# A change to a kernel

A Trainium2 kernel in Tile for eight cores. Each change is traced through the code before it is run; then its result is given, and at the end why.

## The inputs

From the reference program:

~~~python
D_MODEL = 1024
BATCH = 1
SEQ = 256
DEPTH = 2
D_CONV_A = 512
CONV_A_WIDTH = 3
D_CONV_B = 512
CONV_B_WIDTH = 31
N_HEADS = 16
HEAD_DIM = 64
D_ATTN = N_HEADS * HEAD_DIM
BLOCK_Q = 128
N_GROUPS = 4
EXPERTS_PER_GROUP = 8
N_EXPERTS = N_GROUPS * EXPERTS_PER_GROUP
TOP_K = 2
D_EXPERT = 512
ROW_CHUNK = 256
LN_EPS = 1e-5
DEEPNORM_ALPHA = (2 * DEPTH) ** 0.25
DEEPNORM_BETA = (8 * DEPTH) ** -0.25
N_EVEN = (DEPTH + 1) // 2
N_ODD = DEPTH // 2
D_IN_EVEN = 3 * D_CONV_A + 2 * D_CONV_B
D_MIX_EVEN = D_CONV_A + D_CONV_B
kernel_name = "hybrid_conv_stickbreak_hmoe_deepnorm"
~~~

The reference program's inputs, by name, type and shape, before any split over the cores:

~~~text
x: bfloat16 [1, 256, 1024]
even_w_in: bfloat16 [1, 1024, 2560]
even_conv_a: bfloat16 [1, 3, 512]
even_conv_b_w: bfloat16 [1, 31, 512]
even_conv_b_bias: bfloat16 [1, 512]
even_norm_b_g: bfloat16 [1, 512]
even_norm_b_b: bfloat16 [1, 512]
even_w_out: bfloat16 [1, 1024, 1024]
odd_w_qkv: bfloat16 [1, 1024, 3072]
odd_w_o: bfloat16 [1, 1024, 1024]
ln_mix_g: bfloat16 [2, 1024]
ln_mix_b: bfloat16 [2, 1024]
ln_ffn_g: bfloat16 [2, 1024]
ln_ffn_b: bfloat16 [2, 1024]
router_group_w: bfloat16 [2, 1024, 4]
router_group_b: bfloat16 [2, 4]
router_expert_w: bfloat16 [2, 1024, 32]
router_expert_b: bfloat16 [2, 32]
expert_w_up: bfloat16 [2, 32, 1024, 1024]
expert_w_down: bfloat16 [2, 32, 512, 1024]
~~~

## The kernel

This version passes the check below.

~~~python
import concourse.bass as bass
from concourse import mybir
AX = ("core_a", "core_b", "hbm")
BF = mybir.dt.bfloat16
F32 = mybir.dt.float32
U32 = mybir.dt.uint32
ALU = mybir.AluOpType
ACTF = mybir.ActivationFunctionType
ALPHA = 4.0 ** 0.25
EPS = 1e-5
C = 32
W = 256 - C
HOLD = {"rs1": 51, "ag1": 57, "w1": 81}
def input_shard_spec():
    return {
        "even_conv_a": (None, None, AX),
        "even_conv_b_w": (None, None, AX),
        "even_conv_b_bias": (None, AX),
        "even_norm_b_g": (None, AX),
        "even_norm_b_b": (None, AX),
        "odd_w_o": (None, AX, None),
        "expert_w_up": (None, AX, None, None),
        "expert_w_down": (None, AX, None, None),
    }
def kernel(tc, ins, outs):
    nc = tc.nc
    SYNC = mybir.DependencyInfo(mybir.DependencyClass.Sync, mybir.DependencyReason.DATA)
    G = [list(range(8))]
    V, S, P, T = nc.vector, nc.scalar, nc.gpsimd, nc.tensor
    import contextlib
    es = contextlib.ExitStack()
    with es:
        es.enter_context(tc.manual_schedule(engines={mybir.EngineType.Activation, mybir.EngineType.PE, mybir.EngineType.DVE, mybir.EngineType.SP}))
        cpool = es.enter_context(tc.sbuf_pool(name="cpool", bufs=1))
        wpool = es.enter_context(tc.sbuf_pool(name="wpool", bufs=12))
        xpool = es.enter_context(tc.sbuf_pool(name="xpool", bufs=2))
        psA = es.enter_context(tc.psum_pool(name="psA", bufs=4))
        psU = es.enter_context(tc.psum_pool(name="psU", bufs=2))
        psD = es.enter_context(tc.psum_pool(name="psD", bufs=2))
        def table(name):
            d = S.preload_act_table_set(name)
            tc.keep_in_program_order(d)
        def ct(shape, dt, name):
            return cpool.tile(shape, dt, name=name)
        def tmp(shape, dt, name):
            return xpool.tile(shape, dt, name=name, tag="t1k", bufs=6)
        def bank(kind, dt=F32):
            n = 512 if dt == F32 else 1024
            if kind == "A":
                return psA.tile([128, n], dt, name="bankA")
            if kind == "U":
                return psU.tile([128, n], dt, name="bankU")
            return psD.tile([128, n], dt, name="bankD")
        def warm(n, kind="D"):
            ps = bank(kind)
            for _ in range(n):
                T.matmul(ps[:], zer[:, 0:128], zer[:], start=True, stop=True)
        zer = ct([128, 512], BF, "zer")
        V.memset(zer[:], 0.0)
        identf = ct([128, 128], F32, "identf")
        P.memset(identf[:], 0.0)
        P.affine_select(out=identf[:], in_=identf[:], compare_op=ALU.not_equal, fill=1.0, base=0,
                        pattern=[[-1, 128]], channel_multiplier=1)
        identb = ct([128, 128], BF, "identb")
        V.tensor_copy(identb[:], identf[:])
        ones = ct([128, 128], BF, "ones")
        V.memset(ones[:], 1.0)
        umask = ct([128, 128], BF, "umask")
        P.affine_select(out=umask[:], in_=ones[:], compare_op=ALU.is_gt, fill=0.0, base=0,
                        pattern=[[1, 128]], channel_multiplier=-1)
        x = ins["x"][0]
        xb = cpool.tile([128, 2, 1024], BF, name="xb", tag="xb")
        prm = ct([37, 64], BF, "prm")
        nc.sync.dma_start(out=xb[:, 0, :], in_=x[0:128, :])
        nc.sync.dma_start(out=xb[:, 1, :], in_=x[128:256, :])
        nc.scalar.dma_start(out=prm[0:31, :], in_=ins["even_conv_b_w"][0])
        nc.scalar.dma_start(out=prm[31:34, :], in_=ins["even_conv_a"][0])
        nc.scalar.dma_start(out=prm[34:35, :], in_=ins["even_conv_b_bias"][:])
        nc.scalar.dma_start(out=prm[35:36, :], in_=ins["even_norm_b_g"][:])
        nc.scalar.dma_start(out=prm[36:37, :], in_=ins["even_norm_b_b"][:])
        table("silu_and_others")
        chunks = []
        def paced(out, in_, dist=4):
            d = nc.sync.dma_start(out=out, in_=in_)
            if len(chunks) >= dist:
                tc.add_manual_dep(d.ins, chunks[-dist].ins.name, SYNC, reason="pace")
            chunks.append(d)
        def hold(k, d):
            if k in HOLD:
                tc.add_manual_dep(chunks[HOLD[k]].ins, d.ins.name, SYNC, reason="hold")
        wup = {}
        wdn = {}
        def load_expert(l, e):
            src = ins["expert_w_up"][l, e].rearrange("(k p) n -> p k n", p=128)
            for hf in range(2):
                if (l, e, hf) == (0, 0, 0):
                    t = wfirst
                else:
                    t = wpool.tile([128, 4, 1024], BF, name="wch")
                for kk in range(4):
                    if (l, e, hf, kk) == (0, 0, 0, 0):
                        continue
                    paced(t[:, kk, :], src[:, 4 * hf + kk, :])
                wup[l, e, hf] = t
        def load_down(l, e):
            t = wpool.tile([128, 4, 1024], BF, name="wch")
            for kk in range(4):
                paced(t[:, kk, :], ins["expert_w_down"][l, e, 128 * kk:128 * kk + 128, :])
            wdn[l, e] = t
        def load_layer(l):
            for q in range(2):
                load_expert(l, 2 * q)
                load_expert(l, 2 * q + 1)
                load_down(l, 2 * q)
                load_down(l, 2 * q + 1)
        wfirst = wpool.tile([128, 4, 1024], BF, name="wch")
        paced(wfirst[:, 0, :], ins["expert_w_up"][0, 0, 0:128, :])
        pid = nc.sync.partition_id()
        pidv = nc.vector.partition_id()
        win = cpool.tile([128, 8, 7, 64], BF, name="win", tag="winq")
        win_src = ins["even_w_in"][0].rearrange("(k p) (s c) -> p k s c", p=128, c=512)
        for s, slot in ((4, 2), (3, 0), (1, 4), (2, 6), (0, 5)):
            nc.sync.dma_start(out=win[:, :, slot, :], in_=win_src[:, :, s, bass.ds(pid * 64, 64)])
        lnp = cpool.tile([4, 8, 256], BF, name="lnp", tag="lnp")
        for n, nm in enumerate(["ln_mix_g", "ln_mix_b", "ln_ffn_g", "ln_ffn_b"]):
            P.dma_start(out=lnp[:, 2 * n:2 * n + 2, :], in_=ins[nm].rearrange("l (j c) -> j l c", j=4))
        rgb = ct([8, 2, 128, 4], BF, "rgb")
        P.dma_start(out=rgb[:].rearrange("k l p n -> k l (p n)"), in_=ins["router_group_w"].rearrange("l (k p) n -> k l (p n)", p=128))
        reb = [wpool.tile([8, 128, 32], BF, name="wch") for l in range(2)]
        for l in range(2):
            P.dma_start(out=reb[l][:].rearrange("k p n -> k (p n)"), in_=ins["router_expert_w"][l].rearrange("(k p) n -> k (p n)", p=128))
        rbb = ct([1, 2, 36], BF, "rbb")
        P.dma_start(out=rbb[:, :, 0:4], in_=ins["router_group_b"][:, :].unsqueeze(0))
        P.dma_start(out=rbb[:, :, 4:36], in_=ins["router_expert_b"][:, :].unsqueeze(0))
        wout = ct([128, 1024], BF, "wout")
        wout_src = ins["even_w_out"][0].rearrange("(s r) n -> s r n", s=2)
        nc.sync.dma_start(out=wout[0:64, :], in_=wout_src[1, bass.ds(pid * 64, 64), :])
        nc.sync.dma_start(out=wout[64:128, :], in_=wout_src[0, bass.ds(pid * 64, 64), :])
        load_layer(0)
        wat = {}
        def load_attn():
            wqkv = cpool.tile([128, 8, 3, 128], BF, name="wqkv", tag="winq")
            wqkv_src = ins["odd_w_qkv"][0].rearrange("(k p) (s c) -> p k s c", p=128, c=1024)
            for s in range(3):
                paced(wqkv[:, :, s, :], wqkv_src[:, :, s, bass.ds(pid * 128, 128)])
            wo = ct([128, 1024], BF, "wo")
            paced(wo[:], ins["odd_w_o"][0])
            wat[0], wat[1] = wqkv, wo
        linc = ct([128, 128], BF, "linc")
        V.tensor_scalar(out=linc[:], in0=umask[:], scalar1=-1.0, scalar2=1.0, op0=ALU.mult, op1=ALU.add)
        mbig = ct([128, 128], BF, "mbig")
        V.tensor_scalar(out=mbig[:], in0=linc[:], scalar1=30000.0, scalar2=None, op0=ALU.mult)
        mneg = ct([128, 128], BF, "mneg")
        V.tensor_scalar(out=mneg[:], in0=linc[:], scalar1=-30000.0, scalar2=None, op0=ALU.mult)
        m16 = ct([128, 16], F32, "m16")
        V.tensor_reduce(out=m16[:], in_=identf[:].rearrange("p (r u) -> p u r", u=16), axis=mybir.AxisListType.X, op=ALU.add)
        sel = ct([128, 2, 32], BF, "sel")
        V.memset(sel[:], 0.0)
        for i in range(2):
            V.tensor_copy(sel[:, i, 16 * i:16 * i + 16], m16[:])
        m32 = ct([128, 32], F32, "m32")
        V.tensor_reduce(out=m32[:], in_=identf[:].rearrange("p (j t) -> p t j", t=32), axis=mybir.AxisListType.X, op=ALU.add)
        blk = ct([128, 1, 4, 32], F32, "blk")
        for n, sg in enumerate([1.0]):
            V.tensor_scalar(out=blk[:, n, :, :], in0=m32[:].unsqueeze(1).to_broadcast([128, 4, 32]),
                            scalar1=sg / 1024.0, scalar2=None, op0=ALU.mult)
        ej = ct([4, 4, 32], BF, "ej")
        V.tensor_copy(ej[:], identf[0:4, 0:4].unsqueeze(2).to_broadcast([4, 4, 32]))
        iotaC = ct([128, C], F32, "iotaC")
        P.iota(iotaC[:], pattern=[[1, C]], base=-1000, channel_multiplier=0, allow_small_or_imprecise_dtypes=True)
        iota32 = ct([32, 32], F32, "iota32")
        P.iota(iota32[:], pattern=[[1, 32]], base=0, channel_multiplier=0, allow_small_or_imprecise_dtypes=True)
        onef = ct([1, 32], F32, "onef")
        V.memset(onef[:], 1.0)
        mhalf = ct([128, 2], F32, "mhalf")
        V.memset(mhalf[:], -0.5)
        r_st = ct([128, 8, 4], F32, "r_st")
        r_rs = [[ct([128, 2, 512], BF, "r_rs%d%d" % (n, hf)) for hf in range(2)] for n in range(2)] * 2
        r_ag = [ct([128, 8, 256], BF, "r_ag%d" % n) for n in range(2)] * 2
        r_w = [ct([128, 2, 4], F32, "r_w%d" % n) for n in range(2)]
        allr = [r_st[:]] + [t[:] for t in r_rs[0] + r_rs[1] + r_ag[:2] + r_w]
        with tc.collective(replica_groups=G, shared_outs=allr, sems=16) as cc:
            nsem = [0]
            def xchg(dst, src, **kw):
                k = nsem[0]
                nsem[0] += 1
                inc = cc.remote_dma_broadcast_einops(dst, src, remote_sem=cc.sems[k], **kw)
                cc.wait_inc(cc.sems[k], inc, acquire=[dst])
            def rs(n, send, hf):
                xchg(r_rs[n][hf][:].rearrange("p i d -> p (i d)"), send[:].rearrange("p i d -> p (i d)"),
                     rearrange="R (S u) f -> S (R u) f", sizes={"u": 16})
            def ag(n, src):
                xchg(r_ag[n][:], src[:], repeat="R (q u) c -> S (R u) q c", sizes={"q": 8, "u": 16})
            def agt(xn):
                ps = bank("U", BF)
                for h in range(2):
                    T.transpose(ps[:, 128 * h:128 * h + 128], xn[:, 128 * h:128 * h + 128], identb[:])
                xnT = ct([128, 256], BF, "xnT")
                hold("ag1", V.tensor_copy(xnT[:], ps[:, 0:256]))
                xchg(r_ag[1][:], xnT[:], repeat="R p f -> S p R f")
            def sum_partials(n):
                ps = bank("U")
                for j in range(4):
                    for i in range(2):
                        T.matmul(ps[32 * j:32 * j + 32, 0:256], sel[:, i, :], r_rs[n][j // 2][:, i, 256 * (j % 2):256 * (j % 2) + 256],
                                 start=(i == 0), stop=(i == 1), tile_position=(0, 32 * j))
                return ps
            def deepnorm(ps, resid, gi, tag, last=False, l=None, w1=2):
                z = tmp([128, 256], F32, "z" + tag)
                st = ct([128, 2], F32, "st" + tag)
                V.scalar_tensor_tensor(out=z[:], in0=resid[:], scalar=ALPHA, in1=ps[:, 0:256], op0=ALU.mult, op1=ALU.add,
                                       accum_out=st[:, 0:1])
                junk = tmp([128, 256], F32, "jk" + tag)
                S.activation(out=junk[:], in_=z[:], func=ACTF.Square, accum_out=st[:, 1:2])
                if l is not None:
                    tp = bank("U")
                    for h in range(2):
                        T.transpose(tp[:, 128 * h:128 * h + 128], z[:, 128 * h:128 * h + 128], identf[:])
                    zt = tmp([128, 2, 128], F32, "zt" + tag)
                    S.copy(zt[:].rearrange("p h t -> p (h t)"), tp[:, 0:256])
                if l is None:
                    warm(w1)
                pst = bank("U")
                T.matmul(pst[:, 0:2], blk[:, 0].rearrange("p j t -> p (j t)"), st[:], start=True, stop=True)
                ms = ct([128, 2], F32, "ms" + tag)
                V.tensor_copy(ms[:], pst[:, 0:2])
                var = ct([128, 1], F32, "var" + tag)
                V.scalar_tensor_tensor(out=var[:], in0=ms[:, 0:1], scalar=ms[:, 0:1], in1=ms[:, 1:2], op0=ALU.mult, op1=ALU.subtract)
                lv = ct([128, 1], F32, "lv" + tag)
                S.activation(out=lv[:], in_=var[:], func=ACTF.Ln, bias=EPS, scale=-1.0)
                rstd = ct([128, 1], F32, "rstd" + tag)
                S.activation(out=rstd[:], in_=lv[:], func=ACTF.Exp, scale=-0.5)
                t1 = tmp([128, 256], F32, "t1" + tag)
                V.scalar_tensor_tensor(out=t1[:], in0=z[:], scalar=ms[:, 0:1], in1=lnv[:, gi], op0=ALU.subtract, op1=ALU.mult)
                xn = ct([128, 256], BF, "xn" + tag)
                V.scalar_tensor_tensor(out=xn[:], in0=t1[:], scalar=rstd[:], in1=lnv[:, gi + 2], op0=ALU.mult, op1=ALU.add)
                if l is not None:
                    lp = bank("U")
                    for h in range(2):
                        for j in range(4):
                            T.matmul(lp[0:32, 0:36], zt[:, h, 32 * j:32 * j + 32], rws[:, 2 * j + h, l, :],
                                     start=(h == 0 and j == 0), stop=(h == 1 and j == 3))
                    router(l, lp, ms, rstd, xn)
                xf = None
                if not last:
                    xf = ct([128, 256], F32, "xf" + tag)
                    V.scalar_tensor_tensor(out=xf[:], in0=t1[:], scalar=rstd[:], in1=lnv[:, gi + 2], op0=ALU.mult, op1=ALU.add)
                return xn, xf
            def router(l, lp, ms, rstd, xn):
                tg = "r%d" % l
                ag(2 * l, xn)
                lt = ct([32, 36], F32, "lt" + tg)
                V.scalar_tensor_tensor(out=lt[:], in0=sW[:, l, :], scalar=ms[0:32, 0:1], in1=lp[0:32, 0:36], op0=ALU.mult, op1=ALU.add)
                lg = ct([32, 36], F32, "lg" + tg)
                V.scalar_tensor_tensor(out=lg[:], in0=lt[:], scalar=rstd[0:32], in1=cW[:, l, :], op0=ALU.mult, op1=ALU.add)
                gm = ct([32, 1], F32, "gm" + tg)
                V.tensor_reduce(out=gm[:], in_=lg[:, 0:4], axis=mybir.AxisListType.X, op=ALU.max)
                pen = ct([32, 4], F32, "pen" + tg)
                V.tensor_scalar(out=pen[:], in0=lg[:, 0:4], scalar1=gm[:], scalar2=-1e30, op0=ALU.is_lt, op1=ALU.mult)
                em = ct([32, 4, 8], F32, "em" + tg)
                V.tensor_tensor(out=em[:], in0=lg[:, 4:36].rearrange("p (g e) -> p g e", g=4),
                                in1=pen[:].unsqueeze(2).to_broadcast([32, 4, 8]), op=ALU.add)
                gs = ct([32, 4], F32, "gs" + tg)
                V.tensor_scalar(out=gs[:], in0=lg[:, 0:4], scalar1=gm[:], scalar2=None, op0=ALU.subtract)
                ge = ct([32, 4], F32, "ge" + tg)
                gsum = ct([32, 1], F32, "gsum" + tg)
                S.activation(out=ge[:], in_=gs[:], func=ACTF.Exp, accum_out=gsum[:])
                emf = em[:].rearrange("p g e -> p (g e)")
                e8 = ct([32, 8], F32, "e8" + tg)
                V.max(out=e8[:], in_=emf)
                es_ = ct([32, 32], F32, "es" + tg)
                V.tensor_scalar(out=es_[:], in0=emf, scalar1=e8[:, 0:1], scalar2=None, op0=ALU.subtract)
                pe = ct([32, 32], F32, "pe" + tg)
                S.activation(out=pe[:], in_=es_[:], func=ACTF.Exp)
                table("silu_and_others")
                ws = ct([32, 32], F32, "ws" + tg)
                s2 = ct([32, 1], F32, "s2" + tg)
                V.scalar_tensor_tensor(out=ws[:], in0=emf, scalar=e8[:, 1:2], in1=pe[:], op0=ALU.is_ge, op1=ALU.mult, accum_out=s2[:])
                den = ct([32, 1], F32, "den" + tg)
                V.tensor_tensor(out=den[:], in0=s2[:], in1=gsum[:], op=ALU.mult)
                rec = ct([32, 1], F32, "rec" + tg)
                V.reciprocal(out=rec[:], in_=den[:])
                wg = ct([32, 32], F32, "wg" + tg)
                hold("w%d" % l, V.tensor_scalar(out=wg[:], in0=ws[:], scalar1=rec[:], scalar2=None, op0=ALU.mult))
                xchg(r_w[l][:], wg[:], rearrange="R (i u) (S e) -> S (R u) i e", sizes={"u": 16, "e": 4, "i": 2, "S": 8})
                if l == 0:
                    prep0(1)
                    prep2(2)
                    prep2(3)
                    prep3(1, P)
                    prep4(1)
                else:
                    warm(8)
            def evac(dst, src, k):
                if k % 2 == 0:
                    return V.tensor_copy(dst, src)
                return S.copy(dst, src)
            def overflow(l, xa, posm, wlf, acc):
                W2 = W // 2
                buf = cpool.tile([128, 3584], BF, name="ovbuf", tag="winq")
                y2 = cpool.tile([128, 2, 512], BF, name="ovy", tag="xb")
                xg2 = buf[:, 0:8 * W].rearrange("p (k c) -> p k c", k=8)
                h2 = buf[:, 8 * W:12 * W].rearrange("p (f c) -> p f c", f=4)
                sm2 = buf[:, 12 * W:14 * W].rearrange("p (i c) -> p i c", i=2)
                sw2 = buf[:, 14 * W:16 * W].rearrange("p (i c) -> p i c", i=2)
                io = tmp([128, 256], F32, "ovio")
                P.iota(io[:], pattern=[[1, 256]], base=C - 1000, channel_multiplier=0, allow_small_or_imprecise_dtypes=True)
                ds = bass.ds
                with tc.For_i(0, 4) as e:
                    for i in range(2):
                        V.tensor_scalar(out=sm2[:, i], in0=io[:, 0:W], scalar1=posm[:, ds(e + 4 * i, 1)], scalar2=None, op0=ALU.is_equal)
                        V.tensor_scalar(out=sw2[:, i], in0=sm2[:, i], scalar1=wlf[:, ds(e + 4 * i, 1)], scalar2=None, op0=ALU.mult)
                    with tc.For_i(0, 4) as j:
                        ps = bank("D")
                        for kk in range(2):
                            for i in range(2):
                                T.matmul(ps[:, 256 * kk:256 * kk + W], xa[:, ds(2 * j + i, 1), 128 * kk:128 * kk + 128].rearrange("p o c -> p (o c)"),
                                         sm2[:, i], start=(i == 0), stop=(i == 1))
                        V.tensor_copy(xg2[:, ds(2 * j, 2), :], ps[:].rearrange("p (k c) -> p k c", k=2)[:, :, 0:W])
                    with tc.For_i(0, 4) as m:
                        wst = cpool.tile([128, 8, 2, 128], BF, name="ovw", tag="lnp")
                        for g in range(2):
                            P.dma_start(out=wst[:, :, g, :], in_=ins["expert_w_up"][l, ds(e, 1), :, ds(512 * g + 128 * m, 128)].rearrange("o (k p) n -> p (o k) n", p=128))
                        ps = bank("U")
                        for g in range(2):
                            for k in range(8):
                                T.matmul(ps[:, 256 * g:256 * g + W], wst[:, k, g, :], xg2[:, k], start=(k == 0), stop=(k == 7))
                        sg = tmp([128, 256], F32, "ovsg")
                        S.activation(out=sg[:, 0:W], in_=ps[:, 0:W], func=ACTF.Silu)
                        V.tensor_tensor(out=h2[:, ds(m, 1), :].rearrange("p o c -> p (o c)"), in0=sg[:, 0:W], in1=ps[:, 256:256 + W], op=ALU.mult)
                    st2 = tmp([128, 2, 2, 128], BF, "ovst")
                    pt = bank("U", BF)
                    for s in range(2):
                        for i in range(2):
                            T.transpose(pt[0:W2, 256 * s + 128 * i:256 * s + 128 * i + 128], sw2[:, i, W2 * s:W2 * s + W2], identb[:])
                    V.tensor_copy(st2[0:W2].rearrange("p s i t -> p (s i t)"), pt[0:W2, 0:512])
                    for n in range(2):
                        wst = cpool.tile([128, 4, 512], BF, name="ovw", tag="lnp")
                        P.dma_start(out=wst[:], in_=ins["expert_w_down"][l, ds(e, 1), :, 512 * n:512 * n + 512].rearrange("o (f p) n -> p (o f) n", p=128))
                        for s in range(2):
                            ps = bank("D")
                            for f in range(4):
                                T.matmul(ps[0:W2, :], h2[:, f, W2 * s:W2 * s + W2], wst[:, f, :], start=(f == 0), stop=(f == 3))
                            V.tensor_copy(y2[0:W2, s, :], ps[0:W2, :])
                        for i in range(2):
                            for s in range(2):
                                T.matmul(acc[i][n][:], st2[0:W2, s, i, :], y2[0:W2, s, :], start=False, stop=True, skip_group_check=True)
            def moe(l, xa):
                tg = "m%d" % l
                wl = r_w[l]
                wlf = wl[:].rearrange("p i e -> p (i e)")
                mask = ct([128, 8], BF, "mask" + tg)
                V.tensor_scalar(out=mask[:], in0=wlf, scalar1=0.0, scalar2=None, op0=ALU.is_gt)
                pp = bank("U")
                T.matmul(pp[:, 0:8], umask[:], mask[:], start=True, stop=True, skip_group_check=True)
                T.matmul(pp[:, 4:8], ones[:], mask[:, 0:4], start=False, stop=True, skip_group_check=True)
                for i in range(2):
                    T.matmul(pp[:, 8:12], ones[:], mask[:, 4 * i:4 * i + 4], start=False, stop=(i == 1), skip_group_check=True)
                posm = ct([128, 8], F32, "posm" + tg)
                V.scalar_tensor_tensor(out=posm[:], in0=mask[:], scalar=-1000.0, in1=pp[:, 0:8], op0=ALU.mult, op1=ALU.add)
                sm = xpool.tile([128, 8, C], BF, name="sm", bufs=1)
                sw = xpool.tile([128, 8, C], BF, name="sw", bufs=1)
                smv = sm[:].rearrange("p (i q b) c -> p q i b c", i=2, q=2)
                posv = posm[:].rearrange("p (i q b) -> p q i b", i=2, q=2)
                for q in range(2):
                    for i in range(2):
                        V.tensor_tensor(out=smv[:, q, i], in0=iotaC[:].unsqueeze(1).to_broadcast([128, 2, C]),
                                        in1=posv[:, q, i].unsqueeze(2).to_broadcast([128, 2, C]), op=ALU.is_equal)
                cnti = ct([1, 1], mybir.dt.int32, "cnti" + tg)
                V.tensor_reduce(out=cnti[:], in_=pp[0:1, 8:12], axis=mybir.AxisListType.X, op=ALU.max)
                P.tensor_tensor(out=sw[:], in0=sm[:], in1=wlf.unsqueeze(2).to_broadcast([128, 8, C]), op=ALU.mult)
                xg = []
                for q in range(2):
                    t = xpool.tile([128, 8, 2 * C], BF, name="xg")
                    for hf in range(2):
                        ps = bank("A")
                        for kk in range(4):
                            k = 4 * hf + kk
                            j, h = k // 2, k % 2
                            for i in range(2):
                                T.matmul(ps[:, 2 * C * kk:2 * C * kk + 2 * C], xa[:, 2 * j + i, 128 * h:128 * h + 128],
                                         sm[:, 4 * i + 2 * q:4 * i + 2 * q + 2, :].rearrange("p e c -> p (e c)"),
                                         start=(i == 0), stop=(i == 1))
                        evac(t[:, 4 * hf:4 * hf + 4, :].rearrange("p k c -> p (k c)"), ps[:, 0:8 * C], hf)
                    xg.append(t)
                swt = []
                def selt(q):
                    ps = bank("U", BF)
                    for i in range(2):
                        T.transpose(ps[0:2 * C, 128 * i:128 * i + 128],
                                    sw[:, 4 * i + 2 * q:4 * i + 2 * q + 2, :].rearrange("p e c -> p (e c)"), identb[:])
                    t = xpool.tile([2 * C, 2, 128], BF, name="swt")
                    V.tensor_copy(t[:].rearrange("p i t -> p (i t)"), ps[0:2 * C, 0:256])
                    swt.append(t)
                hs = {}
                ups = {}
                def up(e, hf):
                    q, b = e // 2, e % 2
                    if hf == 0:
                        ups[e] = bank("U")
                    ps = ups[e]
                    w = wup[l, e, hf]
                    for m in range(8):
                        for kk in range(4):
                            T.matmul(ps[:, C * m:C * m + C], w[:, kk, 128 * m:128 * m + 128],
                                     xg[q][:, 4 * hf + kk, C * b:C * b + C], start=(hf == 0 and m == 0 and kk == 0),
                                     stop=(hf == 1 and kk == 3), skip_group_check=True)
                    if hf == 1:
                        sg = xpool.tile([128, 4 * C], F32, name="sg")
                        S.activation(out=sg[:], in_=ps[:, 0:4 * C], func=ACTF.Silu)
                        h = xpool.tile([128, 4, C], BF, name="h", bufs=3)
                        V.tensor_tensor(out=h[:].rearrange("p f c -> p (f c)"), in0=sg[:], in1=ps[:, 4 * C:8 * C], op=ALU.mult)
                        hs[e] = h
                dn = {}
                def down(e):
                    q, b = e // 2, e % 2
                    if b == 0:
                        dn[q] = [bank("D"), bank("D")]
                    w = wdn[l, e]
                    for fk in range(4):
                        for dk in range(8):
                            ps = dn[q][dk // 4]
                            o = 2 * C * (dk % 4) + C * b
                            T.matmul(ps[:, o:o + C], w[:, fk, 128 * dk:128 * dk + 128], hs[e][:, fk, :],
                                     start=(b == 0 and fk == 0 and dk % 4 == 0), stop=(fk == 3), skip_group_check=True)
                        if e == 3 and fk < 3:
                            warm(1, "U")
                def ytev(q):
                    t = xpool.tile([128, 8, 2 * C], BF, name="yt")
                    for hf in range(2):
                        evac(t[:, 4 * hf:4 * hf + 4, :].rearrange("p k c -> p (k c)"), dn[q][hf][:, 0:8 * C], hf)
                    return t
                def ytr(t, kind):
                    y = xpool.tile([2 * C, 2, 512], BF, name="y")
                    for n in range(2):
                        ps = bank(kind, BF)
                        for dk in range(4):
                            T.transpose(ps[0:2 * C, 128 * dk:128 * dk + 128], t[:, 4 * n + dk, :], identb[:])
                        evac(y[:, n, :], ps[0:2 * C, 0:512], n)
                    return y
                acc = []
                def comb(q, y, n):
                    for i in range(2):
                        T.matmul(acc[i][n][:], swt[q][:, i, :], y[:, n, :], start=(q == 0), stop=(q == 1))
                up(0, 0)
                up(0, 1)
                selt(0)
                selt(1)
                up(1, 0)
                up(1, 1)
                down(0)
                up(2, 0)
                up(2, 1)
                down(1)
                yt0 = ytev(0)
                up(3, 0)
                y0 = ytr(yt0, "D")
                up(3, 1)
                acc += [[bank("A") for n in range(2)] for i in range(2)]
                down(2)
                down(3)
                yt1 = ytev(1)
                comb(0, y0, 0)
                y1 = ytr(yt1, "U")
                comb(0, y0, 1)
                for n in range(2):
                    comb(1, y1, n)
                rv = nc.values_load(cnti[0:1, 0:1], engines=[mybir.EngineType.PE, mybir.EngineType.Activation, mybir.EngineType.DVE, mybir.EngineType.Pool, mybir.EngineType.SP])
                with tc.If(rv > C, preferred_fallthrough_block=False):
                    overflow(l, xa, posm, wlf, acc)
                if l == 0:
                    load_attn()
                    load_layer(1)
                for n in range(2):
                    send = xpool.tile([128, 2, 512], BF, name="send")
                    for i in range(2):
                        d = evac(send[:, i, :], acc[i][n][:], i)
                    rs(2 * l + 1, send, n)
                if l == 0:
                    hold("rs1", d)
            warm(7)
            xT = cpool.tile([128, 8, 256], BF, name="xT", tag="xT")
            for g in range(4):
                ps = bank("A", BF)
                for kk in range(2):
                    k = 2 * g + kk
                    for a in range(2):
                        T.transpose(ps[:, 256 * kk + 128 * a:256 * kk + 128 * a + 128], xb[:, a, 128 * k:128 * k + 128], identb[:])
                evac(xT[:, 2 * g:2 * g + 2, :].rearrange("p k t -> p (k t)"), ps[:, 0:512], g)
                if g % 2 == 0:
                    V.tensor_copy(win[:, :, 3 - g, :], win[:, :, 2 - g, :])
            prm_ps = bank("A")
            prmd = ct([37, 2, 64], BF, "prmd")
            V.tensor_copy(prmd[:], prm[:].unsqueeze(1).to_broadcast([37, 2, 64]))
            T.matmul(prm_ps[:, 0:37], prmd[:].rearrange("p s c -> p (s c)"), identb[0:37, 0:37], start=True, stop=True)
            prmT = ct([128, 38], F32, "prmT")
            V.memset(prmT[:], 0.0)
            V.tensor_copy(prmT[:, 0:37], prm_ps[:, 0:37])
            halfw = ct([128, 31], F32, "halfw")
            V.tensor_scalar(out=halfw[:], in0=prmT[:, 0:31], scalar1=0.5, scalar2=None, op0=ALU.mult)
            dg = ct([128, 16, 64], BF, "dg")
            V.memset(dg[64:128, 15, :], 0.0)
            V.tensor_tensor(out=dg[0:64], in0=identb[0:64, 0:64].unsqueeze(1).to_broadcast([64, 16, 64]),
                            in1=halfw[0:64, 0:31:2].unsqueeze(2).to_broadcast([64, 16, 64]), op=ALU.mult)
            V.tensor_tensor(out=dg[64:128, 0:15], in0=identb[64:128, 64:128].unsqueeze(1).to_broadcast([64, 15, 64]),
                            in1=halfw[64:128, 1:31:2].unsqueeze(2).to_broadcast([64, 15, 64]), op=ALU.mult)
            dga = ct([64, 3, 64], BF, "dga")
            V.tensor_tensor(out=dga[:], in0=identb[0:64, 0:64].unsqueeze(1).to_broadcast([64, 3, 64]),
                            in1=prmT[0:64, 31:34].unsqueeze(2).to_broadcast([64, 3, 64]), op=ALU.mult)
            selb = ct([37, 128], BF, "selb")
            V.tensor_copy(selb[:], identb[0:37, 34:35].to_broadcast([37, 128]))
            pv = bank("A")
            pa = bank("A")
            for s, col in ((2, 256), (0, 0)):
                for k in range(8):
                    T.matmul(pv[:, col:col + 256], win[:, k, s:s + 2, :].rearrange("p s c -> p (s c)"), xT[:, k, :],
                             start=(k == 0), stop=(k == 7))
            for k in range(8):
                T.matmul(pa[0:64, 256:512], win[:, k, 6, :], xT[:, k, :], start=(k == 0), stop=(k == 7))
            for k in range(8):
                T.matmul(pa[:, 0:256], win[:, k, 4:6, :].rearrange("p s c -> p (s c)"), xT[:, k, :], start=(k == 0), stop=(k == 7))
            g2 = ct([128, 288], BF, "g2")
            V.memset(g2[:], 0.0)
            th = tmp([128, 256], F32, "th")
            S.activation(out=th[:], in_=pv[:, 256:512], func=ACTF.Tanh, scale=0.5)
            V.scalar_tensor_tensor(out=g2[0:64, 30:286], in0=th[0:64], scalar=1.0, in1=pv[0:64, 0:256], op0=ALU.add, op1=ALU.mult)
            V.scalar_tensor_tensor(out=g2[64:128, 29:285], in0=th[64:128], scalar=1.0, in1=pv[64:128, 0:256], op0=ALU.add, op1=ALU.mult)
            p2 = ct([64, 258], BF, "p2")
            V.memset(p2[:, 0:2], 0.0)
            av = tmp([64, 256], F32, "av")
            S.copy(av[:], pa[0:64, 256:512])
            V.tensor_tensor(out=p2[:, 2:258], in0=av[:], in1=pa[0:64, 0:256], op=ALU.mult)
            ab = ct([128, 256], F32, "ab")
            S.copy(ab[64:128], pa[64:128, 0:256])
            pc = bank("A")
            for i in range(2):
                for kk in range(16):
                    T.matmul(pc[:, 64 * i:64 * i + 64], g2[:, 2 * kk + 128 * i:2 * kk + 128 * i + 128], dg[:, kk, :],
                             start=(kk == 0), stop=False)
                T.matmul(pc[:, 64 * i:64 * i + 64], selb[:], prm[:], start=False, stop=True)
            st0 = ct([128, 4], F32, "st0")
            V.tensor_reduce(out=st0[:, 0:2], in_=pc[:, 0:128].rearrange("p (i c) -> p i c", i=2), axis=mybir.AxisListType.X, op=ALU.add)
            sqj = tmp([128, 256], F32, "sqj")
            for i in range(2):
                S.activation(out=sqj[:, 64 * i:64 * i + 64], in_=pc[:, 64 * i:64 * i + 64], func=ACTF.Square, accum_out=st0[:, 2 + i:3 + i])
            gbt = ct([128, 2, 64], F32, "gbt")
            V.tensor_copy(gbt[:].rearrange("p i c -> p (i c)"), pc[:, 0:128])
            xchg(r_st[:], st0[:], repeat="R p c -> S p R c")
            pca = bank("A")
            for kk in range(3):
                T.matmul(pca[64:128, 0:256], dga[:, kk, :], p2[:, kk:kk + 256], start=(kk == 0), stop=(kk == 2),
                         tile_position=(0, 64))
            yT = ct([128, 256], BF, "yT")
            V.tensor_tensor(out=yT[64:128], in0=ab[64:128], in1=pca[64:128, 0:256], op=ALU.mult)
            lnv = ct([128, 8, 256], BF, "lnv")
            xres = ct([128, 256], F32, "xres0")
            own = ct([128, 2, 32], BF, "own")
            V.memset(own[:], 0.0)
            for i in range(2):
                V.tensor_copy(own[:, i, 16 * i:16 * i + 16], identb[:, bass.ds(pidv * 16, 16)])
            rwf = ct([128, 2, 8, 36], F32, "rwf")
            rbf = ct([1, 2, 36], F32, "rbf")
            P.tensor_copy(rbf[:], rbb[:])
            onesf = ct([128, 32], F32, "onesf")
            P.memset(onesf[:], 1.0)
            gcol = ct([128, 4, 4, 2], F32, "gcol")
            rws = ct([128, 8, 2, 36], F32, "rws")
            bbc = ct([128, 2, 8, 32], F32, "bbc")
            sW = ct([32, 2, 36], F32, "sW")
            cW = ct([32, 2, 36], F32, "cW")
            def prep0(l):
                ps = bank("D")
                for n in range(36):
                    src = rgb[:, l, :, n] if n < 4 else reb[l][:, :, n - 4]
                    T.matmul(ps[:, 8 * n:8 * n + 8], src, identb[0:8, 0:8], start=True, stop=True)
                S.copy(rwf[:, l], ps[:, 0:288].rearrange("p (n k) -> p k n", k=8))
            def prep1():
                ps = bank("D")
                for v in range(4):
                    for h in range(2):
                        T.matmul(ps[:, 8 * v + 4 * h:8 * v + 4 * h + 4], lnp[:, v, 128 * h:128 * h + 128], identb[0:4, 0:4],
                                 start=True, stop=True)
                S.copy(gcol[:].rearrange("p v j h -> p v h j"), ps[:, 0:32].rearrange("p (v h j) -> p v h j", v=4, h=2))
                ps = bank("D")
                for i in range(2):
                    for j in range(4):
                        T.matmul(ps[32 * j:32 * j + 32, 0:256], own[:, i, :], xb[:, i, 256 * j:256 * j + 256],
                                 start=(i == 0), stop=(i == 1), tile_position=(0, 32 * j))
                S.copy(xres[:], ps[:, 0:256])
            def prep2(n):
                ps = bank("D")
                T.matmul(ps[:], ej[:].rearrange("p j t -> p (j t)"),
                         lnp[:, 2 * n:2 * n + 2, :].rearrange("p a c -> p (a c)"), start=True, stop=True)
                S.copy(lnv[:, 2 * n:2 * n + 2, :].rearrange("p a c -> p (a c)"), ps[:])
            def prep3(l, eng):
                eng.tensor_tensor(out=rws[:, :, l, :], in0=rwf[:, l], in1=gcol[:, l].rearrange("p j h -> p (j h)").unsqueeze(2).to_broadcast([128, 8, 36]), op=ALU.mult)
                eng.tensor_copy(bbc[:, l], gcol[:, 2 + l].rearrange("p j h -> p (j h)").unsqueeze(2).to_broadcast([128, 8, 32]))
            def prep4(l):
                ps = bank("D")
                for k in range(8):
                    T.matmul(ps[0:32, 0:36], onesf[:], rws[:, k, l, :], start=(k == 0), stop=(k == 7))
                T.matmul(ps[0:32, 36:72], onef[:], rbf[:, l, :], start=True, stop=False)
                for k in range(8):
                    T.matmul(ps[0:32, 36:72], bbc[:, l, k, :], rwf[:, l, k, :], start=False, stop=(k == 7))
                S.activation(out=sW[:, l, :], in_=ps[0:32, 0:36], func=ACTF.Copy, scale=-1.0)
                S.copy(cW[:, l, :], ps[0:32, 36:72])
            prep0(0)
            prep1()
            prep2(0)
            prep2(1)
            tot = ct([128, 4], F32, "tot0")
            V.tensor_reduce(out=tot[:], in_=r_st[:].rearrange("p r c -> p c r"), axis=mybir.AxisListType.X, op=ALU.add)
            mb = ct([128, 4], F32, "mb")
            V.tensor_scalar(out=mb[:], in0=tot[:], scalar1=1.0 / 512.0, scalar2=None, op0=ALU.mult)
            msq = ct([128, 2], F32, "msq")
            V.tensor_tensor(out=msq[:], in0=mb[:, 0:2], in1=mb[:, 0:2], op=ALU.mult)
            vb = ct([128, 2], F32, "vb")
            V.scalar_tensor_tensor(out=vb[:], in0=mb[:, 2:4], scalar=EPS, in1=msq[:], op0=ALU.add, op1=ALU.subtract)
            rsb = ct([128, 2], F32, "rsb")
            P.tensor_tensor(out=rsb[:], in0=vb[:], in1=mhalf[:], op=ALU.pow)
            nb = ct([128, 2, 64], BF, "nb")
            for i in range(2):
                V.tensor_scalar(out=nb[:, i, :], in0=gbt[:, i, :], scalar1=mb[:, i:i + 1], scalar2=rsb[:, i:i + 1],
                                op0=ALU.subtract, op1=ALU.mult)
            pnb = bank("A", BF)
            for i in range(2):
                T.transpose(pnb[0:64, 128 * i:128 * i + 128], nb[:, i, :], identb[:])
            S.activation(out=yT[0:64], in_=pnb[0:64, 0:256], func=ACTF.Silu, scale=prmT[0:64, 35:36], bias=prmT[0:64, 36:37])
            def project(k, oT, w):
                for n in range(2):
                    send = xpool.tile([128, 2, 512], BF, name="send")
                    for i in range(2):
                        ps = bank("A")
                        T.matmul(ps[:], oT[:, 128 * i:128 * i + 128], w[:, 512 * n:512 * n + 512], start=True, stop=True)
                        d = evac(send[:, i, :], ps[:], i)
                    rs(k, send, n)
                hold("rs%d" % k, d)
            prep3(0, V)
            project(0, yT, wout)
            table("natural_log_exp_and_others")
            prep4(0)
            xn, xf = deepnorm(sum_partials(0), xres, 0, "a", l=0)
            moe(0, r_ag[0])
            warm(8)
            table("natural_log_exp_and_others")
            xn, xf2 = deepnorm(sum_partials(1), xf, 4, "b")
            agt(xn)
            wqkv, wo = wat[0], wat[1]
            warm(10)
            xT2 = r_ag[1][:].rearrange("p r (h j i u) -> p h j i r u", h=2, j=4, i=2)
            pq = bank("A")
            for k in range(8):
                T.matmul(pq[:, 0:256], wqkv[:, k, 0, :], xT2[:, k % 2, k // 2], start=(k == 0), stop=(k == 7))
            pk = bank("A")
            for k in range(8):
                T.matmul(pk[:, 0:256], wqkv[:, k, 1, :], xT2[:, k % 2, k // 2], start=(k == 0), stop=(k == 7))
            qT = ct([128, 256], BF, "qT")
            S.activation(out=qT[:], in_=pq[:, 0:256], func=ACTF.Copy, scale=0.125)
            kT = ct([128, 256], BF, "kT")
            V.tensor_copy(kT[:], pk[:, 0:256])
            kN = ct([128, 256], BF, "kN")
            V.tensor_scalar(out=kN[:], in0=kT[:], scalar1=-1.0, scalar2=None, op0=ALU.mult)
            po = bank("U")
            zs, sps, prs = [], [], []
            for h in range(2):
                r = slice(64 * h, 64 * h + 64)
                pz = bank("A")
                T.matmul(pz[:, 0:256], kT[r, 0:128], qT[r, :], start=True, stop=True, skip_group_check=True)
                T.matmul(pz[:, 256:384], kT[r, 128:256], qT[r, 128:256], start=False, stop=True, skip_group_check=True)
                T.matmul(pz[:, 0:128], identb[:], mneg[:], start=False, stop=True, skip_group_check=True)
                T.matmul(pz[:, 256:384], identb[:], mneg[:], start=False, stop=True, skip_group_check=True)
                zs.append(pz)
            pvv = bank("D")
            for k in range(8):
                T.matmul(pvv[:, 0:256], wqkv[:, k, 2, :], xT2[:, k % 2, k // 2], start=(k == 0), stop=(k == 7))
            vT = ct([128, 256], BF, "vT")
            V.tensor_copy(vT[:], pvv[:, 0:256])
            vt = ct([128, 2, 128], BF, "vt")
            for h in range(2):
                r = slice(64 * h, 64 * h + 64)
                pr = bank("A")
                T.matmul(pr[:, 0:256], kN[r, 0:128], qT[r, :], start=True, stop=True, skip_group_check=True)
                T.matmul(pr[:, 256:384], kN[r, 128:256], qT[r, 128:256], start=False, stop=True, skip_group_check=True)
                T.matmul(pr[:, 0:128], identb[:], mbig[:], start=False, stop=True, skip_group_check=True)
                T.matmul(pr[:, 256:384], identb[:], mbig[:], start=False, stop=True, skip_group_check=True)
                prs.append(pr)
            warm(3)
            pvt = bank("U", BF)
            for a in range(2):
                T.transpose(pvt[:, 128 * a:128 * a + 128], vT[:, 128 * a:128 * a + 128], identb[:])
            azs, sps, ats = [], [], []
            for h in range(2):
                az = xpool.tile([128, 384], F32, name="az")
                S.activation(out=az[:], in_=zs[h][:, 0:384], func=ACTF.Abs)
                azs.append(az)
            for h in range(2):
                S.activation(out=azs[h][:], in_=azs[h][:], func=ACTF.Exp, scale=-1.0)
            for h in range(2):
                S.activation(out=azs[h][:], in_=azs[h][:], func=ACTF.Ln, bias=1.0)
                sp = xpool.tile([128, 384], BF, name="sp")
                V.scalar_tensor_tensor(out=sp[:], in0=zs[h][:, 0:384], scalar=0.0, in1=azs[h][:], op0=ALU.max, op1=ALU.add)
                sps.append(sp)
            V.tensor_copy(vt[:].rearrange("p a d -> p (a d)"), pvt[:, 0:256])
            for h in range(2):
                sp = sps[h]
                pr = prs[h]
                T.matmul(pr[:, 0:256], linc[:], sp[:, 0:256], start=False, stop=True, skip_group_check=True)
                T.matmul(pr[:, 128:256], ones[:], sp[:, 256:384], start=False, stop=True, skip_group_check=True)
                T.matmul(pr[:, 256:384], linc[:], sp[:, 256:384], start=False, stop=True, skip_group_check=True)
                at = xpool.tile([128, 384], BF, name="at")
                S.activation(out=at[:], in_=pr[:, 0:384], func=ACTF.Exp, scale=-1.0)
                ats.append(at)
                warm(1)
            for h in range(2):
                r = slice(64 * h, 64 * h + 64)
                at = ats[h]
                T.matmul(po[r, 0:256], vt[:, 0, r], at[:, 0:256], start=True, stop=True, tile_position=(0, 64 * h), skip_group_check=True)
                T.matmul(po[r, 128:256], vt[:, 1, r], at[:, 256:384], start=False, stop=True, tile_position=(0, 64 * h), skip_group_check=True)
            oT = ct([128, 256], BF, "oT")
            V.tensor_copy(oT[:], po[:, 0:256])
            project(2, oT, wo)
            warm(8)
            xn, xf3 = deepnorm(sum_partials(2), xf2, 1, "c", l=1)
            moe(1, r_ag[2])
            warm(5)
            table("natural_log_exp_and_others")
            xn, _ = deepnorm(sum_partials(3), xf3, 5, "d", last=True)
            fin = r_ag[3][:].rearrange("p (j i) c -> p j i c", i=2)
            ov = outs[0][0].rearrange("(i p) (j c) -> p j i c", i=2, j=4)
            for hf in range(2):
                xchg(r_ag[3][:, 4 * hf:4 * hf + 4, :], xn[64 * hf:64 * hf + 64, :], repeat="R (q u) c -> S (R u) q c", sizes={"q": 4, "u": 16})
                for i in range(2):
                    (nc.sync if i == 0 else nc.scalar).dma_start(out=ov[:, 2 * hf:2 * hf + 2, i], in_=fin[:, 2 * hf:2 * hf + 2, i])
~~~

## The check

Each version is built for the chip and then run in the instruction-level simulator with its race detector on. The run must end, and the outputs must be finite and agree with the reference within bounds. A version can fail by a data race, a semaphore race, a deadlock, NaN or inf, wrong values, a read of memory that it has not written, or a refusal by the build. The simulator fills memory that was never written with NaN and refuses most reads of bytes that still belong to an earlier tile. Tile gives a tile its slot at its first write; tiles of one tag take their slots in the order in which the code first writes them, while other ready work may be reordered; a deadlock over slots is found when the kernel is built.

## Change 1, to the kernel above

~~~diff
--- before.py
+++ after.py
@@ -297,34 +297,34 @@
                 return S.copy(dst, src)
             def overflow(l, xa, posm, wlf, acc):
                 W2 = W // 2
-                buf = cpool.tile([128, 3584], BF, name="ovbuf", tag="winq")
-                y2 = cpool.tile([128, 2, 512], BF, name="ovy", tag="xb")
-                xg2 = buf[:, 0:8 * W].rearrange("p (k c) -> p k c", k=8)
-                h2 = buf[:, 8 * W:12 * W].rearrange("p (f c) -> p f c", f=4)
-                sm2 = buf[:, 12 * W:14 * W].rearrange("p (i c) -> p i c", i=2)
-                sw2 = buf[:, 14 * W:16 * W].rearrange("p (i c) -> p i c", i=2)
+                ds = bass.ds
+                xg2 = cpool.tile([128, 8, W], BF, name="ovx", tag="xT")
+                buf = cpool.tile([128, 8, W], BF, name="ovb", tag="xb")
+                y2 = cpool.tile([128, 2, 512], BF, name="ovy", tag="dg")
+                h2, sm2, sw2 = buf[:, 0:4], buf[:, 4:6], buf[:, 6:8]
                 io = tmp([128, 256], F32, "ovio")
                 P.iota(io[:], pattern=[[1, 256]], base=C - 1000, channel_multiplier=0, allow_small_or_imprecise_dtypes=True)
-                ds = bass.ds
                 with tc.For_i(0, 4) as e:
                     for i in range(2):
                         V.tensor_scalar(out=sm2[:, i], in0=io[:, 0:W], scalar1=posm[:, ds(e + 4 * i, 1)], scalar2=None, op0=ALU.is_equal)
                         V.tensor_scalar(out=sw2[:, i], in0=sm2[:, i], scalar1=wlf[:, ds(e + 4 * i, 1)], scalar2=None, op0=ALU.mult)
-                    with tc.For_i(0, 4) as j:
-                        ps = bank("D")
-                        for kk in range(2):
+                    for h in range(2):
+                        with tc.For_i(0, 4) as j:
+                            ps = bank("U")
                             for i in range(2):
-                                T.matmul(ps[:, 256 * kk:256 * kk + W], xa[:, ds(2 * j + i, 1), 128 * kk:128 * kk + 128].rearrange("p o c -> p (o c)"),
+                                T.matmul(ps[:, 0:W], xa[:, ds(2 * j + i, 1), 128 * h:128 * h + 128].rearrange("p o c -> p (o c)"),
                                          sm2[:, i], start=(i == 0), stop=(i == 1))
-                        V.tensor_copy(xg2[:, ds(2 * j, 2), :], ps[:].rearrange("p (k c) -> p k c", k=2)[:, :, 0:W])
+                            V.tensor_copy(xg2[:, ds(2 * j + h, 1), :].rearrange("p o c -> p (o c)"), ps[:, 0:W])
                     with tc.For_i(0, 4) as m:
                         wst = cpool.tile([128, 8, 2, 128], BF, name="ovw", tag="lnp")
                         for g in range(2):
                             P.dma_start(out=wst[:, :, g, :], in_=ins["expert_w_up"][l, ds(e, 1), :, ds(512 * g + 128 * m, 128)].rearrange("o (k p) n -> p (o k) n", p=128))
                         ps = bank("U")
-                        for g in range(2):
-                            for k in range(8):
-                                T.matmul(ps[:, 256 * g:256 * g + W], wst[:, k, g, :], xg2[:, k], start=(k == 0), stop=(k == 7))
+                        T.matmul(ps[:], zer[:, 0:128], zer[:], start=True, stop=False, skip_group_check=True)
+                        with tc.For_i(0, 8) as k:
+                            for g in range(2):
+                                T.matmul(ps[:, 256 * g:256 * g + W], wst[:, ds(k, 1), g, :].rearrange("p o c -> p (o c)"),
+                                         xg2[:, ds(k, 1), :].rearrange("p o c -> p (o c)"), start=False, stop=True, skip_group_check=True)
                         sg = tmp([128, 256], F32, "ovsg")
                         S.activation(out=sg[:, 0:W], in_=ps[:, 0:W], func=ACTF.Silu)
                         V.tensor_tensor(out=h2[:, ds(m, 1), :].rearrange("p o c -> p (o c)"), in0=sg[:, 0:W], in1=ps[:, 256:256 + W], op=ALU.mult)
@@ -337,14 +337,14 @@
                     for n in range(2):
                         wst = cpool.tile([128, 4, 512], BF, name="ovw", tag="lnp")
                         P.dma_start(out=wst[:], in_=ins["expert_w_down"][l, ds(e, 1), :, 512 * n:512 * n + 512].rearrange("o (f p) n -> p (o f) n", p=128))
-                        for s in range(2):
-                            ps = bank("D")
+                        with tc.For_i(0, 2) as s:
+                            ps = bank("U")
                             for f in range(4):
-                                T.matmul(ps[0:W2, :], h2[:, f, W2 * s:W2 * s + W2], wst[:, f, :], start=(f == 0), stop=(f == 3))
-                            V.tensor_copy(y2[0:W2, s, :], ps[0:W2, :])
+                                T.matmul(ps[0:W2, :], h2[:, f, ds(W2 * s, W2)], wst[:, f, :], start=(f == 0), stop=(f == 3))
+                            V.tensor_copy(y2[0:W2, ds(s, 1), :].rearrange("p o c -> p (o c)"), ps[0:W2, :])
                         for i in range(2):
                             for s in range(2):
-                                T.matmul(acc[i][n][:], st2[0:W2, s, i, :], y2[0:W2, s, :], start=False, stop=True, skip_group_check=True)
+                                T.matmul(acc[i][n][:], st2[0:W2, s, i, :], y2[0:W2, s, :], start=False, stop=False, skip_group_check=True)
             def moe(l, xa):
                 tg = "m%d" % l
                 wl = r_w[l]
@@ -441,7 +441,7 @@
                 acc = []
                 def comb(q, y, n):
                     for i in range(2):
-                        T.matmul(acc[i][n][:], swt[q][:, i, :], y[:, n, :], start=(q == 0), stop=(q == 1))
+                        T.matmul(acc[i][n][:], swt[q][:, i, :], y[:, n, :], start=(q == 0), stop=(q == 1), skip_group_check=True)
                 up(0, 0)
                 up(0, 1)
                 selt(0)
@@ -458,20 +458,19 @@
                 up(3, 1)
                 acc += [[bank("A") for n in range(2)] for i in range(2)]
                 down(2)
-                down(3)
-                yt1 = ytev(1)
                 comb(0, y0, 0)
-                y1 = ytr(yt1, "U")
                 comb(0, y0, 1)
-                for n in range(2):
-                    comb(1, y1, n)
                 rv = nc.values_load(cnti[0:1, 0:1], engines=[mybir.EngineType.PE, mybir.EngineType.Activation, mybir.EngineType.DVE, mybir.EngineType.Pool, mybir.EngineType.SP])
                 with tc.If(rv > C, preferred_fallthrough_block=False):
                     overflow(l, xa, posm, wlf, acc)
                 if l == 0:
                     load_attn()
                     load_layer(1)
+                down(3)
+                yt1 = ytev(1)
+                y1 = ytr(yt1, "U")
                 for n in range(2):
+                    comb(1, y1, n)
                     send = xpool.tile([128, 2, 512], BF, name="send")
                     for i in range(2):
                         d = evac(send[:, i, :], acc[i][n][:], i)
@@ -498,7 +497,7 @@
             V.tensor_copy(prmT[:, 0:37], prm_ps[:, 0:37])
             halfw = ct([128, 31], F32, "halfw")
             V.tensor_scalar(out=halfw[:], in0=prmT[:, 0:31], scalar1=0.5, scalar2=None, op0=ALU.mult)
-            dg = ct([128, 16, 64], BF, "dg")
+            dg = cpool.tile([128, 16, 64], BF, name="dg", tag="dg")
             V.memset(dg[64:128, 15, :], 0.0)
             V.tensor_tensor(out=dg[0:64], in0=identb[0:64, 0:64].unsqueeze(1).to_broadcast([64, 16, 64]),
                             in1=halfw[0:64, 0:31:2].unsqueeze(2).to_broadcast([64, 16, 64]), op=ALU.mult)
~~~

### Trace

1. Hunks, in order.
 - `overflow` buffers: `ovx` takes tag `xT`, `ovb` tag `xb`, `ovy` tag `dg`; tag `winq` is no longer used there. `h2, sm2, sw2` become views of `ovb`.
 - Gather: the `kk` pair in one D bank becomes `h` outside and `j` inside, with one U bank per trip.
 - Up projection: a `zer` matmul over a U bank, then `For_i(0, 8) as k` with `start=False`.
 - Down projection: `For_i(0, 2) as s` with U banks; the final matmuls into `acc` get `stop=False`.
 - `comb` gains `skip_group_check=True`.
 - `moe` order: `down(3)`, `ytev(1)`, `ytr(yt1,"U")` and `comb(1,...)` move behind the `If` and behind `load_attn`/`load_layer(1)`.
 - `dg` gets an explicit tag.

2. Sizes and lifetimes of the borrowed slots. `xT` is 8·256·2 = 4096 B and `ovx` 8·224·2 = 3584 B. `xb` is 2·1024·2 = 4096 B and `ovb` 3584 B. `dg` is 16·64·2 = 2048 B and `ovy` 2·512·2 = 2048 B. `winq` is still sized by `win`, 8·7·64·2 = 7168 B, so nothing grows. Last readers: `xT` in the `pv`/`pa` matmuls, `dg` in the `pc` matmuls, `xb` in `prep1()`. All are written before `moe(0, ...)`, and no later line names them (`xT2` is a view of `r_ag[1]`). For l=1 each tag passes from one overflow tile to the next. `lnp`, under `ovw`, is last read by `prep2(2)` and `prep2(3)` inside `router(0)`. These close.

3. Are all the bytes read also written? `sm2 = buf[:, 4:6]` and `sw2 = buf[:, 6:8]` are written for i=0,1 over 224 columns at the top of each `e`. For `xg2`, h=0 with j=0..3 writes rows 0,2,4,6 and h=1 writes 1,3,5,7, so all eight exist before `m`. Row 2j+h corresponds to d-model block k=2j+h, matching `j, h = k // 2, k % 2` in `moe` and the weight view `(k p)`. The stationary slice `xa[:, 2j+i, 128h:...]` agrees with the main gather. `h2` rows m=0..3 are each written before `n`. `y2[0:112, s]` is written at s=0 and s=1 and read only at `0:W2`. No NaN fill is reached.

4. The up accumulation in overflow. `T.matmul(ps[:], zer[:, 0:128], zer[:], start=True, stop=False, ...)` writes 512 columns on 128 partitions: zeros, with all has_written bits set. For k=0, g=0 then adds at 0:224 and g=1 at 256:480; k=4 and k=7 do the same. The Trainium skill's page on PSUM states that a matmul without `first_mm` adds where the bit is set, and that `last_mm` has no effect; with `skip_group_check=True` on all these matmuls, `stop=True` on every trip is harmless. On each `m` trip the bank is re-zeroed by the same line. In the older form g=1's `start` cleared g=0's bits only after g=0 was complete; that ordering is no longer needed. The sum is right. `zer` was written by `V.memset` and is never overwritten.

5. The new dynamic operands. `wst[:, ds(k,1), g, :]` is a stationary operand of [128,128], the same form as the older `xa[:, ds(2*j+i,1), ...]`. `xg2[:, ds(k,1), :]` is moving, 224 columns, bf16, at byte 448·k, aligned. `h2[:, f, ds(W2*s, W2)]` starts 0 or 112 elements into a row, giving M=112 and output `ps[0:112]`, 512 fp32, one bank. Each dynamic dimension is in the free axis, so partitions still come from dim 0. Writes of `xg2` and `y2` are VectorE writes into SBUF from one PSUM input. All are legal.

6. PSUM banks over the moved `If`. Does overflow collide with the open group in `dn[1]`? D slots, in order: `dn[0]` takes two, `ytr(yt0,"D")` two after `ytev(0)`, and `dn[1]` two at `down(2)`. Those last two stay live over the `If`. Had the body kept `bank("D")`, it would wait for a slot that only the later `ytev(1)` frees. The diff changes every D in `overflow` to U: gather, up, `pt` and down all use U. U has two slots. Their holders before the `If` are `pp`, `selt` and `ups[0..3]`; `ups[3]` is last read by the `h` multiply in `up(3, 1)`, and `pp[0:1, 8:12]` by `cnti`, both ahead of the `If`. Thus both U slots can be released without anything behind the `If`. Closed.

7. Does the interruption damage `dn[1]`? `down(2)` starts each bank at fk=0, dk%4=0, which clears the bank's bits, then fills columns 64·(dk%4)+0..31. `down(3)` uses 64·(dk%4)+32..63 with `start=False`: bits clear, so it overwrites first and adds for fk=1..3. No overflow matmul targets those banks. `warm(1, "U")` also stays out of them. The values hold.

8. `acc` over three contributors. `comb(0, y0, n)` has `start=True, stop=False` over the full [128,512] bank. Overflow adds four experts, each with s=0,1, `start=False`. `comb(1, y1, n)` adds with `start=False, stop=True`. Each `acc[i][n]` has its own A bank (four slots, four tiles), so no other `start` clears its bits. The evacuation follows `comb(1,y1,n)` for the same n; for n=0 PE goes on to n=1 in other banks. Addition order changes only fp32 rounding. `swt` (two slots, two tiles), `y0` and `h` (three slots; `hs[1]`..`hs[3]`) remain live, and overflow uses none of those tags.

9. Weight slots, the main deadlock question: `load_layer(1)` now precedes `down(3)`, which reads `wdn[0,3]`. Layer 0 plus `reb` is 14 `wch` tiles in 12 slots; the last two fit once `reb` or `wfirst` is released. Layer 1 writes 12 tiles, the twelfth needing the slot of `wdn[0,3]`, freed by `down(3)` on PE. SP would wait there. Does PE's path to `down(3)` need SP? After the `If`, `down(3)` needs `hs[3]`, `wdn[0,3]` (loaded before the `If` on SP), `dn[1]` and U banks. None is behind SP's wait. The chain is one-way.

10. The holds. Chunks 0..47 are layer 0, 48..51 `load_attn`, 52..99 layer 1. `HOLD["rs1"]` = 51 makes the `wo` load wait for the last evacuation `d`, now following `down(3)` and `comb(1)`. That evacuation needs PE, ACT and DVE work, no chunk ≥ 51. So SP sits at chunk 51 until `down(3)` has finished, and the twelfth tile's slot is free by then. Chunks 57 and 81 wait for `agt` and the l=1 `wg`; their weights, chunk 51 included, come before those waits in the queue. `chunks[51]` exists when `hold("rs1", d)` runs, and `d` is assigned in the loop. For l=1, SP's `If` follows all its loads, whose conditions are already met by `wg`. No cycle.

11. Loops and release. Nesting is now e→m→k, three deep. `ps` is first written before the `k` loop and read after it, inside the same `m` body. `xg2` gets its slot in the first `j` loop and `y2` in the `s` loop, though both tiles are created outside `e`. In the older body `buf` and `y2` were likewise created outside `e` and first written within it, one level shallower. How the builder places release for the deeper first write is not printed; nothing shown makes it fail. Dependencies between loop trips come from the back-edge barrier, and generated semaphores cover V→PE on `xg2`, `h2` and `y2`.

12. Weighing. Slot sizes, bank use, accumulate bits, byte coverage and the SP holds all close. The riskiest access is the overflow body running while `dn[1]` is open; it is closed by `ps = bank("U")` in every overflow stage. The remaining doubt is the deeper loop nest with dynamic operands. The forecast is that the version passes.

Verdict before the run: it passes the check (chance of passing: 79 in 100).

### Result

The version passed the check.

## Why change 1 passed

A near version deadlocked:

~~~text
concourse.bass_interp.DeadlockException: Deadlock detected!
Tile bankD_1205 (needed by I-1171, BassTileConditionalBlock from kernel.py::464) is waiting for a slot of tag 'bankD' (without tag= or offset=, a tile's tag is its name) of pool 'psD' (bufs=2); all of that tag's slots are held by bankD_1126, bankD_1127.
If the tiles on a line above must be live at the same time, raise bufs= for their tag or give some of them another tag.
Core 0, ins I-1315, InstDMACopy from kernel.py::84 deadlocked waiting for instruction I-1171, BassTileConditionalBlock from kernel.py::464 to start in instruction I-1315
[cut]
~~~

From that version to this one:

~~~diff
--- before.py
+++ after.py
@@ -311,5 +311,5 @@
                     for h in range(2):
                         with tc.For_i(0, 4) as j:
-                            ps = bank("D")
+                            ps = bank("U")
                             for i in range(2):
                                 T.matmul(ps[:, 0:W], xa[:, ds(2 * j + i, 1), 128 * h:128 * h + 128].rearrange("p o c -> p (o c)"),
~~~

The place most easily broken is the two `bankD` slots across the moved `If`. `down(2)` fills `dn[1] = [bank("D"), bank("D")]`. The change puts `down(3)` and `ytev(1)`, the last writers and readers of those banks, behind `with tc.If(rv > C, ...)`. With `bufs=2`, no D slot can come free before the block ends.

The gather line `ps = bank("U")` keeps this right. The near version differs only there, with `bank("D")`. Its message says `bankD_1205`, needed by the conditional block I-1171, waits while `bankD_1126` and `bankD_1127` hold all slots of `psD`; tiles of one tag are first written in code order, and the last two D tiles before the block's are `dn[1]`, which only `ytev(1)` releases, so these are the two `dn[1]` tiles. PE, ACT, DVE and SP are under `tc.manual_schedule`, and the message shows that the releasing work did not run ahead of the block that needs the slot. I-1315, a DMA copy, is reported waiting for that block too.

In the kernel before the change, `bank("D")` in `overflow` was safe because `down(3)` and `yt1 = ytev(1)` stood before the `If`. U is free of this: the last reads of `pp` and `ups[3]` precede the `If`, and `ytr(yt1, "U")` and `warm(1, "U")` follow it.

The deciding rule, that a tile needs a free slot of its tag, comes from the message and the check text.

On a chip. No chip run of this version is shown, and a pass in the simulator leaves that open.

The trace in hindsight. The forecast was right. Step 6 decided it: it names `dn[1]` as live over the `If` and says a body kept on `bank("D")` would wait for a slot "only the later `ytev(1)` frees", which is the near version's deadlock.

Step 9 is false in "SP would wait there": chunk 51 already holds SP until the last `send` evacuation, which comes after `down(3)`, so the slot of `wdn[0,3]` is free by the twelfth layer 1 tile, as step 10 found. The chunk counts 0..47, 48..51 and 52..99 recount correctly.

Step 8 is false in saying that `swt`, `y0` and `hs[1]`..`hs[3]` all "remain live": `down(1)`, `down(2)` and both `comb(0, y0, n)` calls precede the `If`, so `y0`, `swt[0]`, `hs[1]` and `hs[2]` have had their last reads, and only `swt[1]` and `hs[3]` of those are needed after it. Its conclusion stands, since `overflow` uses none of those tags.

Step 11 left slot release under the deeper loops to unseen builder behaviour; the result settles that this version builds. Whether `rv > C` ever held, so that the overflow body executed, is not shown.

To carry over. When work that frees a tag's slots is moved behind a conditional block, count which tiles of that tag stay live across the block, and check that every tile the block allocates uses a tag whose slots can be freed before it.
